# A change to a kernel

A Trainium2 kernel in Tile. Each change is traced through the code before it is run; then its result is given, and at the end why.

## The inputs

From the reference program:

~~~python
D_MODEL = 1024
BATCH = 1
SEQ = 2048
DEPTH = 1
HEAD_DIM = 64
MIX_WIDTH = D_MODEL
ATTN_HEADS = 6
ATTN_KV_HEADS = 2
ATTN_GROUP = ATTN_HEADS // ATTN_KV_HEADS
ATTN_WIDTH = ATTN_HEADS * HEAD_DIM
ATTN_KV_WIDTH = ATTN_KV_HEADS * HEAD_DIM
WINDOW = 128
BLOCK_Q = 128
N_BUCKETS = 32
MAX_EXACT = N_BUCKETS // 2
MAX_DISTANCE = WINDOW
RWKV_HEADS = 6
RWKV_HEAD_DIM = 64
RWKV_WIDTH = RWKV_HEADS * RWKV_HEAD_DIM
D_DECAY_LORA = 32
D_AAA_LORA = 32
D_MV_LORA = 16
D_GATE_LORA = 64
RWKV_SHIFT_COLS = 3 * RWKV_WIDTH + D_DECAY_LORA + D_AAA_LORA + D_GATE_LORA
MEM_TOKENS = 256
MEM_HEADS = 4
MEM_WIDTH = MIX_WIDTH - ATTN_WIDTH - RWKV_WIDTH
IN_BASE = ATTN_WIDTH + 2 * ATTN_KV_WIDTH + RWKV_SHIFT_COLS + MEM_WIDTH
D_FF = 2816
CONV_WIDTH = 3
EPS = 1e-6
GN_EPS = 64e-5
L2_EPS = 1e-12
kernel_name = "hybrid_swa_rwkv7_memory_convffn"
~~~

The reference program's inputs, by name, type and shape:

~~~text
x: float32 [1, 2048, 1024]
mem: float32 [1, 256, 1024]
rel_bias: float32 [32, 6]
mix_norm_g: float32 [1, 1024]
w_in: float32 [1, 1024, 2176]
w_in_vres: float32 [0, 1024, 16]
attn_q_norm: float32 [1, 64]
attn_k_norm: float32 [1, 64]
attn_sinks: float32 [1, 6]
rwkv_mu: float32 [1, 1280]
rwkv_mu_vres: float32 [0, 16]
rwkv_w0: float32 [1, 384]
rwkv_w2: float32 [1, 32, 384]
rwkv_a0: float32 [1, 384]
rwkv_a2: float32 [1, 32, 384]
rwkv_v0: float32 [0, 384]
rwkv_v2: float32 [0, 16, 384]
rwkv_g2: float32 [1, 64, 384]
rwkv_k_k: float32 [1, 384]
rwkv_k_a: float32 [1, 384]
rwkv_r_k: float32 [1, 6, 64]
rwkv_ln_w: float32 [1, 384]
rwkv_ln_b: float32 [1, 384]
mem_norm_g: float32 [1, 1024]
w_mem_kv: float32 [1, 1024, 512]
mem_q_norm: float32 [1, 64]
mem_k_norm: float32 [1, 64]
w_out: float32 [1, 1024, 1024]
ffn_norm_g: float32 [1, 1024]
w_up: float32 [1, 1024, 5632]
conv_w: float32 [1, 3, 5632]
conv_b: float32 [1, 5632]
w_down: float32 [1, 2816, 1024]
~~~

## The kernel

This version passes the check below. Parts that the changes do not touch are left out, as marked.

~~~python
import heapq
import math
import re
from contextlib import ExitStack, contextmanager
import numpy as np
import concourse.bass as bass
from concourse import mybir
F32 = mybir.dt.float32
F32R = mybir.dt.float32r
I32 = mybir.dt.int32
AF = mybir.ActivationFunctionType
ALU = mybir.AluOpType
AX = mybir.AxisListType
PSUM = bass.MemoryType.PSUM
P = 128
SEQ = 2048
D = 1024
KC = D // P
NT = SEQ // P
BLK = 512
NB = SEQ // BLK
TPB = BLK // P
NIN = 17
FF = 2816
NFC = FF // P
HALF = 2 * BLK
STAGES = ((0, 4), (8, 4), (16, 3))
C0 = math.exp(-0.5)
NEG = -1.0e30
CST = {}
# ... lines 31 to 34 left out
CSTW = _off
PPC = {}
# ... lines 37 to 41 left out
PPW = _off
CH_Q, CH_KA, CH_VA, CH_R, CH_K, CH_V, CH_L, CH_M = 0, 3, 4, 5, 8, 11, 14, 15
ORDER = [14, 8, 5, 9, 6, 10, 7, 3, 11, 12, 13, 4, 0, 1, 2, 15, 16]
class View:
    def __init__(self, t, path, shape, box, dt):
        self.t, self.path, self.shape, self.box, self.dt = t, path, tuple(shape), box, dt
    def _to(self, step, shape, box=None, dt=None):
        return View(self.t, self.path + (step,), shape, box or self.box, dt or self.dt)
    def __getitem__(self, idx):
        idx = idx if isinstance(idx, tuple) else (idx,)
        shape, box = [], []
        for d, n in enumerate(self.shape):
            i = idx[d] if d < len(idx) else slice(None)
            if isinstance(i, slice):
                r = range(n)[i]
                shape.append(len(r))
                box.append((r[0], r[-1] + 1))
            else:
                box.append((i, i + 1))
        return self._to(("__getitem__", (idx if len(idx) > 1 else idx[0],), {}), shape, None if self.path else tuple(box))
    def rearrange(self, pat, **kw):
        lhs, rhs = ([g.strip("()").split() for g in re.findall(r"\([^)]*\)|\S+", s)] for s in pat.split("->"))
        size = dict(kw)
        for g, n in zip(lhs, self.shape):
            free = [x for x in g if x not in size]
            for x in free:
                size[x] = n // math.prod(size[y] for y in g if y != x)
        return self._to(("rearrange", (pat,), kw), [math.prod(size[x] for x in g) for g in rhs])
    def bitcast(self, dt):
        return self._to(("bitcast", (dt,), {}), self.shape, dt=dt)
    def unsqueeze(self, i):
        return self._to(("unsqueeze", (i,), {}), self.shape[:i] + (1,) + self.shape[i:])
    def broadcast_to(self, shape):
        return self._to(("broadcast_to", (shape,), {}), shape)
    def ap(self, off, pattern):
        return self._to(("ap", (off, pattern), {}), [n for _, n in pattern])
    def real(self):
        r = self.t.made()
        for f, a, k in self.path:
            r = bass.AP(r.tensor, r.offset + a[0], a[1]) if f == "ap" else getattr(r, f)(*a, **k)
        return r
class Tile_:
    def __init__(self, pool, shape, dt, name, tag, bufs):
        self.pool, self.shape, self.dt, self.name, self.tag, self.bufs = pool, shape, dt, name, tag, bufs
        self.log, self.users, self.obj = [], [], None
    def made(self):
        if self.obj is None:
            kw = {} if self.tag is None else {"tag": self.tag}
            self.obj = self.pool.obj.tile(self.shape, self.dt, name=self.name, bufs=self.bufs, **kw)
        return self.obj
class Pool_:
    def __init__(self, name, bufs, space=None, side=None):
        self.name, self.bufs, self.space, self.side = name, bufs, space, side
        self.rings, self.users, self.obj = {}, [], None
    def tile(self, shape, dt, name, tag=None, bufs=None):
        t = Tile_(self, shape, dt, name, tag, bufs or self.bufs)
        return View(t, (), shape, tuple((0, n) for n in shape), dt)
class Op:
    __slots__ = ("eng", "fn", "a", "k", "dur", "lat", "deps", "succ", "n", "ready", "start", "end", "low", "level", "order", "head", "boost")
class Recorder:
    ENG = ("tensor", "vector", "scalar", "gpsimd", "sync")
    LAT = {"tensor": dict(tensor=0, vector=197, scalar=197, gpsimd=224, sync=200),
# ... lines 104 to 106 left out
    def __init__(self):
        self.ops, self.pools, self.stacks, self.barrier = [], [], {}, {}
        self.boost = 0
        for e in self.ENG:
            setattr(self, e, Engine_(self, e))
    def pool(self, name, bufs, space=None, side=None):
        p = Pool_(name, bufs, space, side)
        self.pools.append(p)
        p.op = self.barrier[space] = self._mark("open", p, [self.barrier[space]] if space in self.barrier else [])
        self.stacks.setdefault((space, side), []).append(p)
        return p
    def close(self, p):
        assert self.stacks[p.space, p.side].pop() is p
        self.barrier[p.space] = self._mark("close", p, [self.barrier[p.space]] + p.users)
    def _mark(self, fn, p, deps):
        o = self._op(None, fn, (p,), {}, 0, 0)
        o.deps, o.order = set(deps), True
        return o
    def _op(self, eng, fn, a, k, dur, lat):
        o = Op()
        o.eng, o.fn, o.a, o.k, o.dur, o.lat, o.order = eng, fn, a, k, dur, lat, False
        o.boost = self.boost
        o.deps, o.n, o.succ, o.head = set(), len(self.ops), [], None
        self.ops.append(o)
        return o
    def add(self, eng, fn, a, k):
        outs = [v for v in (k.get("out"), k.get("accum_out")) if v is not None] or [a[0]]
        ins = [v for v in list(a) + list(k.values()) if isinstance(v, View) and not any(v is w for w in outs)]
        outs = [v for v in outs if isinstance(v, View)]
        dur, lat = cost(eng, fn, a, k)
        o = self._op(eng, fn, a, k, dur, lat)
        for v, w in [(v, False) for v in ins] + [(v, True) for v in outs]:
            t = v.t
            o.deps.add(t.pool.op)
            if not t.users:
                t.pool.rings.setdefault(t.tag or t.name, []).append(t)
            box = v.box if t.pool.space != PSUM else tuple((0, n) for n in t.shape)
            keep = []
            for p, b, pw in t.log:
                if (w or pw) and p is not o and all(x0 < y1 and y0 < x1 for (x0, x1), (y0, y1) in zip(b, box)):
                    o.deps.add(p)
                    if w and all(y0 <= x0 and x1 <= y1 for (x0, x1), (y0, y1) in zip(b, box)):
                        continue
                keep.append((p, b, pw))
            keep.append((o, box, w))
            t.log = keep
            if not t.users or t.users[-1] is not o:
                t.users.append(o)
                t.pool.users.append(o)
        return o
    @contextmanager
    def group(self, whole=False):
        n = len(self.ops)
        yield
        for o in self.ops[n + 1:]:
            o.head = self.ops[n]
            if whole:
                o.head.deps.update(d for d in o.deps if d.n < n)
    def slots(self):
        for p in self.pools:
            for tag, ring in p.rings.items():
                held = []
                for t in ring:
                    if len(held) == t.bufs:
                        q = min(held, key=lambda q: q.users[-1].n)
                        assert q.users[-1].n < t.users[0].n, (p.name, tag, t.name)
                        held.remove(q)
# ... lines 174 to 178 left out
    def delay(self, o, s):
        if o.order or s.order:
            return 0
        return o.lat + 2000 + SLACK if o.lat else self.LAT[o.eng][s.eng]
    def order(self):
        self.slots()
        for o in self.ops:
            for d in o.deps:
                d.succ.append(o)
        best, out = None, self.ops
        for k in range(PASSES):
            follower = {}
            for o in reversed(out):
                o.level = o.dur + max((s.level + self.delay(o, s) for s in o.succ), default=0)
                o.level += o.boost
                if k and o.eng in CHAINED:
                    if o.eng in follower:
                        o.level = max(o.level, o.dur + follower[o.eng].level)
                    follower[o.eng] = o
            for o in self.ops:
                if o.head:
                    o.level = o.head.level
            out = self.run()
            end = max(o.end for o in out)
            if best is None or end < best[0]:
                best = end, out, [(o.start, o.end, o.ready) for o in out]
        for o, (o.start, o.end, o.ready) in zip(*best[1:]):
            pass
        return best[1]
    def run(self):
# ... lines 209 to 215 left out
        def release(o):
            o.ready = 0.0
            for d in o.deps:
# ... lines 219 to 222 left out
                else:
                    t = d.end + (900 + SLACK if d.lat else self.LAT[d.eng][o.eng])
                o.ready = max(o.ready, t)
            if o.eng is None:
                o.start = o.end = o.ready
                out.append(o)
                follow(o)
            else:
                heapq.heappush(soon[o.eng], (o.ready, o.n, o))
        def follow(o):
            for s in o.succ:
                left[s] -= 1
                if left[s] == 0:
                    release(s)
        for o in ops:
            if not o.deps:
                release(o)
        while True:
            best = None
            for e in self.ENG:
# ... lines 243 to 246 left out
                else:
                    continue
                if best is None or t < best[0]:
                    best = (t, e)
            if best is None:
                break
            t, e = best
            while soon[e] and soon[e][0][0] <= t:
                o = heapq.heappop(soon[e])[2]
                heapq.heappush(now[e], (-o.level, o.n, o))
            o = heapq.heappop(now[e])[2]
            if soon[e] and o.dur > 150:
                c = min((c for c in soon[e] if c[0] < t + min(WAIT, o.dur) and c[2].level > o.level), default=None)
                if c:
                    heapq.heappush(now[e], (-o.level, o.n, o))
# ... lines 262 to 264 left out
            if o.lat:
                free[e] = t + (max(o.dur, DMAQ * o.lat) if e == "sync" else o.dur)
                hw = max(hw, t) + 475
                dma = max(dma, hw + 650) + o.lat
                o.end = dma + (500 if e == "gpsimd" else 0)
            else:
                o.end = free[e] = t + o.dur
            out.append(o)
            follow(o)
        assert len(out) == len(ops)
        return out
    def emit(self, tc):
        nc, open_ = tc.nc, {}
        real = lambda v: v.real() if isinstance(v, View) else v
        out = self.out = self.order()
        with tc.manual_schedule():
            for o in out:
                if o.eng is None:
                    p = o.a[0]
                    if o.fn == "open":
                        kw = {k: v for k, v in (("space", p.space), ("side", p.side)) if v is not None}
                        open_[p] = tc.tile_pool(name=p.name, bufs=p.bufs, reuse_waits="tile", **kw)
                        p.obj = open_[p].__enter__()
                    else:
                        open_.pop(p).__exit__(None, None, None)
                else:
                    getattr(getattr(nc, o.eng), o.fn)(*map(real, o.a), **{k: real(v) for k, v in o.k.items()})
        return open_
class Engine_:
    def __init__(self, rec, name):
        self.rec, self.name = rec, name
    def __getattr__(self, fn):
        return lambda *a, **k: self.rec.add(self.name, fn, a, k)
WAIT = 100
SLACK = 1500
WR = 4
WS = 3
WA = 3
WBB = 3
TB = 3
UB = 3
PASSES = 1
BOOST = 0
COL64 = 65
DMAQ = 1
WB = (2, 3)
OPB = 2
CHAINED = ("tensor",)
def cost(eng, fn, a, k):
    out = k["out"] if "out" in k else a[0]
    n = math.prod(out.shape[1:])
    vecs = sum(isinstance(k.get(v), View) for v in ("scalar", "scalar1", "scalar2", "bias", "scale", "accum_out"))
    src = [v for v in (k.get("in_"), k.get("in0"), k.get("in1")) if isinstance(v, View)]
    psum = any(v.t.pool.space == PSUM for v in src + [out] if isinstance(v, View))
    if fn == "dma_start":
        v = out if isinstance(out, View) else k["in_"]
        size = max(4 * math.prod(v.shape), 20000)
        return (1050, size / 360) if eng == "gpsimd" else (60, size / 360)
    if eng == "tensor":
        if fn == "transpose":
            return 109, 0
        m, c = math.prod(a[1].shape[1:]), math.prod(a[2].shape[1:])
        if out.box[0][0] >= 64:
            return COL64, 0
        if a[1].dt == F32R:
            return max(c / 2.4, m / 1.2) + 14, 0
        return 2 * (max(c / 1.2, m / 1.2) + 2), 0
    if fn in ("reduce_max", "reduce_sum"):
        n = math.prod(k["in_"].shape[1:])
    if eng == "gpsimd":
        if k.get("op") == ALU.pow:
            return 300 + 165 * n, 0
        return (150 + 2.1 * n if fn == "tensor_tensor" else 122 + 0.6 * n), 0
    if eng == "scalar":
        return (50 if psum else 93) + 93 * vecs + n / 1.2, 0
    if fn in ("tensor_scalar", "tensor_copy") and not psum:
        n /= 2
    return 62 + 67 * vecs + n / 0.96 + (7 if fn == "tensor_tensor" else 0), 0
class K:
    def __init__(self, ctx, tc, a, out):
        self.ctx, self.tc, self.a, self.out = ctx, tc, a, out
        self.nc = self.rec = Recorder()
    def consts(self):
        nc, tc, a = self.nc, self.tc, self.a
        p = self.rec.pool("const", 1)
        self.cp = p
        c = p.tile([P, CSTW], F32, name="cst")
# ... lines 352 to 354 left out
        pp = p.tile([P, PPW], F32, name="pp")
        nc.sync.dma_start(out=pp, in_=a["pp"])
        self.pp = {n: pp[:, o:o + w] for n, (o, w) in PPC.items()}
        self.ident = self.c["ident"]
        self.mh = self.cp.tile([P, 10], F32, name="mh")
        nc.vector.memset(self.mh, -0.5)
        self.one = self.cp.tile([P, 1], F32, name="one")
        nc.vector.memset(self.one, 1.0)
    def bcast(self, tile, vec, n):
        self.nc.sync.dma_start(out=tile, in_=bass.AP(vec.tensor, 0, [[0, P], [1, n]]))
    def setup(self, p, r):
        nc, a = self.nc, self.a
        v = nc.vector
        self.lnw = p.tile([P, 384], F32, name="lnw")
        self.bcast(self.lnw, a["rwkv_ln_w"], 384)
        self.lnb = p.tile([P, 384], F32, name="lnb")
        self.bcast(self.lnb, a["rwkv_ln_b"], 384)
        self.sink = p.tile([P, 6], F32, name="sink")
        self.bcast(self.sink, a["attn_sinks"], 6)
        self.w2 = p.tile([98, 384], F32R, name="w2")
        self.a2 = p.tile([96, 384], F32R, name="a2")
        self.g2 = [p.tile([P, 384], F32R, name=f"g2{n}") for n in "hl"]
        sel = self.c["sel"]
        for dst, src, n in ((self.w2, a["w2p"], 98), (self.a2, a["a2p"], 96)):
            raw, hi, lo = [r.tile([P, 384], F32R if k else F32, name="uv", bufs=4)[0:n] for k in range(3)]
# ... lines 380 to 384 left out
        raw = r.tile([P, 384], F32, name="uv", bufs=4)
# ... lines 386 to 388 left out
        self.nkk = p.tile([P, 3], F32, name="nkk")
        v.tensor_scalar(out=self.nkk, in0=pp["k_k"], scalar1=-1.0, scalar2=None, op0=ALU.mult)
        self.hka = p.tile([P, 3], F32, name="hka")
        v.tensor_scalar(out=self.hka, in0=pp["k_a"], scalar1=0.5, scalar2=None, op0=ALU.mult)
        self.oka = p.tile([P, 3], F32, name="oka")
        v.tensor_scalar(out=self.oka, in0=pp["k_a"], scalar1=-0.5, scalar2=1.0, op0=ALU.mult, op1=ALU.add)
        self.ha0 = p.tile([P, 3], F32, name="ha0")
        v.tensor_scalar(out=self.ha0, in0=pp["a0"], scalar1=0.5, scalar2=None, op0=ALU.mult)
        self.ga = p.tile([P, 1], F32, name="ga")
        v.scalar_tensor_tensor(out=self.ga, in0=pp["gq"], scalar=0.125, in1=pp["gk"], op0=ALU.mult, op1=ALU.mult)
        self.gm = p.tile([P, 1], F32, name="gm")
        v.scalar_tensor_tensor(out=self.gm, in0=pp["gmq"], scalar=0.125, in1=pp["gmk"], op0=ALU.mult, op1=ALU.mult)
        self.om = p.tile([P, 10], F32, name="om")
        v.tensor_scalar(out=self.om, in0=pp["mu"], scalar1=-1.0, scalar2=1.0, op0=ALU.mult, op1=ALU.add)
        self.carry = [p.tile([P, 10], F32, name=f"carry{n}") for n in range(2)]
        nc.vector.memset(self.carry[0], 0.0)
        self.rsb = p.tile([P, NT, 10], F32, name="rsb")
        self.bon = p.tile([P, NT, 6], F32, name="bon")
    def setup_b(self, p):
        nc = self.nc
        self.S = [p.tile([P, 3, P], F32, name=f"S{i}") for i in range(2)]
        self.ND = [p.tile([P, 3, P], F32, name=f"ND{i}") for i in range(1)]
        self.TD = p.tile([P, 3, P], F32, name="TD")
        self.X = [p.tile([64, 12, 64], F32, name=f"X{i}") for i in range(2)]
        for t in self.S + self.ND + [self.TD] + self.X:
            nc.gpsimd.memset(t, 0.0)
    def bias_table(self, ps, p):
        nc, a, ts = self.nc, self.a, p["t"]
        rb = p["x"].tile([33, 6], F32, name="rb", bufs=1)
        nc.vector.memset(rb[32:33], 1.0)
        nc.sync.dma_start(out=rb[0:32], in_=a["rel_bias"])
        oh = p["r"].tile([33, 384], F32, name="oh", tag="bkt", bufs=4)
        nc.sync.dma_start(out=oh, in_=a["oneh"])
        t = ps.tile([P, 512], F32, name="pb", tag="ip")
        nc.tensor.matmul(t[0:6, 0:384], rb, oh, start=True, stop=True)
        s = p["r"].tile([6, 384], F32, name="bs", tag="bkt", bufs=4)
        nc.vector.tensor_copy(out=s, in_=t[0:6, 0:384])
        d = self.dp.tile([6, 384], F32, name="bias_d")
        nc.sync.dma_start(out=d, in_=s)
        ex = p["r"].tile([P, P], F32, name="ex", tag="bkt", bufs=4)
        nc.sync.dma_start(out=ex, in_=a["exch"])
        yield
        for q in range(3):
            tb = p["r"].tile([P, 2, 256], F32, name="tb", tag="ar", bufs=2)
            nc.sync.dma_start(out=tb, in_=d.ap(2 * q * 384, [[1, P], [384, 2], [1, 256]]))
            t = ps.tile([P, 512], F32, name="pb2", tag="ip")
            nc.tensor.matmul(t, ex, tb.rearrange("p h k -> p (h k)"), start=True, stop=True)
            o = p["r"].tile([P, 512], F32, name="tbo", tag="ar", bufs=2)
            nc.vector.tensor_copy(out=o, in_=t)
            self.later(self.dbias[:, q * 512:(q + 1) * 512], o)
    def split_in(self, raw, hi, lo):
        self.nc.scalar.copy(out=hi, in_=raw)
        self.nc.vector.tensor_tensor(out=lo, in0=raw, in1=hi.bitcast(F32), op=ALU.subtract)
        return hi, lo
    def piece(self, wp, src, q, n=(4, 4), raw=None, pre="w"):
        if raw is None:
            raw = wp.tile([P, 512], F32, name=pre + "raw", bufs=n[0])
        self.nc.sync.dma_start(out=raw, in_=src[:, q * 512:(q + 1) * 512])
        return self.split_in(raw, *(wp.tile([P, 512], F32R, name=pre + k, bufs=n[1]) for k in ("hi", "lo")))
    def weights(self, wp, src, n=(4, 4), pre="w"):
        return [self.piece(wp, src, q, n, None, pre) for q in range(2)]
    def later(self, o, i):
        self.nc.sync.dma_start(out=o, in_=i)
    def rms(self, xt, xp, junk):
        nc = self.nc
        ss = xp.tile([P, 1], F32, name="ss", bufs=4)
        nc.scalar.activation(out=junk, in_=xt, func=AF.Square, accum_out=ss)
        nc.vector.tensor_scalar(out=ss, in0=ss, scalar1=1.0 / D, scalar2=1e-6, op0=ALU.mult, op1=ALU.add)
        rs = xp.tile([P, 1], F32, name="rs", bufs=8)
        nc.gpsimd.tensor_tensor(out=rs, in0=ss, in1=self.mh[:, 0:1], op=ALU.pow)
        return rs
    def x_rms(self, p, src):
        xt = p["x"].tile([P, D], F32, name="xt", bufs=2)
        self.nc.sync.dma_start(out=xt, in_=src)
        return self.rms(xt, p["x"], self.tp.tile([P, D], mybir.dt.bfloat16, name="vt", tag="vt", bufs=1))
    def first(self, p, ps, hh, hl):
        nc = self.nc
        g = p["r"].tile([P, 32, 32], F32, name="g0", tag="nb", bufs=1).rearrange("p a b -> p (a b)")
        self.bcast(g, self.a["mix_norm_g"], D)
        for t in range(TPB):
            xt = (p["x"].tile([P, D], F32, name="xt", bufs=2) if t < 2 else
                  p["r"].tile([P, 12, P], F32, name="x0", tag="gmk", bufs=2)
                  .rearrange("p a b -> p (a b)")[:, 0:D])
            nc.sync.dma_start(out=xt, in_=self.a["x"][t * P:(t + 1) * P])
            rs = self.rms(xt, p["x"], self.tp.tile([P, D], mybir.dt.bfloat16, name="vt", tag="vt", bufs=1))
            nc.vector.scalar_tensor_tensor(out=xt, in0=xt, scalar=rs, in1=g, op0=ALU.mult, op1=ALU.mult)
            for q in range(2):
                tp = ps.tile([P, 512], F32, name="tp", tag="ip")
                for k in range(4):
                    kc = 4 * q + k
                    nc.tensor.transpose(tp[:, k * P:(k + 1) * P], xt[:, kc * P:(kc + 1) * P], self.ident)
                k, c = slice(4 * q, 4 * q + 4), slice(t * P, (t + 1) * P)
                self.split_in(tp.rearrange("p (k t) -> p k t", k=4), hh[:, k, c], hl[:, k, c])
    def x_bcast(self, p, ps, rss):
        n = len(rss) * P
        tp = ps.tile([P, 512], F32, name="tps", tag="ip")
        for t, rs in enumerate(rss):
            self.nc.tensor.transpose(tp[:, t * P:(t + 1) * P], rs.broadcast_to([P, P]), self.ident)
        bc = p["x"].tile([P, BLK], F32, name="xb", bufs=1)[:, :n]
        self.nc.scalar.copy(out=bc, in_=tp[:, :n])
        return bc
    def x_scale(self, p, src, bc, g):
        n = bc.shape[1]
        xk = p["x"].tile([P, BLK], F32, name="xk", bufs=3)[:, :n]
        self.nc.sync.dma_start(out=xk, in_=src)
        self.nc.vector.scalar_tensor_tensor(out=xk, in0=xk, scalar=g, in1=bc, op0=ALU.mult, op1=ALU.mult)
        return xk
    def mm3(self, out, lh, ll, rh, rl, first, last):
        nc = self.nc
        nc.tensor.matmul(out, lh, rh, start=first, stop=False)
        nc.tensor.matmul(out, lh, rl, start=False, stop=False)
        nc.tensor.matmul(out, ll, rh, start=False, stop=last)
    def proj(self, ps, w, hh, hl, tag):
        out = ps.tile([P, 512], F32, name="mm", tag=tag)
        with self.rec.group():
            for kc in range(KC):
                s = slice((kc % 4) * P, (kc % 4 + 1) * P)
                wh, wl = w[kc // 4]
                self.mm3(out, wh[:, s], wl[:, s], hh[:, kc], hl[:, kc], kc == 0, kc == KC - 1)
        return out
    def stats(self, ps, sq, out):
        n = out.shape[1]
        tp = ps.tile([P, 512], F32, name="st", tag="ip")[:, 0:n * P]
        for t in range(n):
            self.nc.tensor.transpose(tp[:, t * P:(t + 1) * P], sq[:, t * P:(t + 1) * P], self.ident)
        self.nc.vector.reduce_sum(out=out, in_=tp.rearrange("p (t h d) -> p t h d", t=n, h=2), axis=AX.X)
    def ones_row(self, p):
        nc = self.nc
        ones = p["t"].tile([2, BLK], F32, name="sh", bufs=2)
        nc.vector.memset(ones, 1.0)
        for q in range(NB):
            nc.sync.dma_start(out=self.dlw[96:98, q * BLK:(q + 1) * BLK], in_=ones)
    def memory(self, p, ps):
        nc, a, ts, rp = self.nc, self.a, p["t"], p["r"]
        dv, rec = nc.vector, self.rec
        rec.boost = BOOST
        hs = []
        for q in range(4):
            raw = (p["x"].tile([P, 2, 256], F32, name="xk", bufs=3) if q < 3 else
                   ts.tile([P, 2, 256], F32, name="mk", tag="raw", bufs=2))
            nc.sync.dma_start(out=raw, in_=a["memT"][2 * q * P:2 * (q + 1) * P].rearrange("(k p) t -> p k t", p=P))
            hs.append([ts.tile([P, 2, 256], F32R, name="m", tag=n[q // 2], bufs=2) for n in (("sh", "ks"), ("kp", "tha"))])
# ... lines 531 to 535 left out
            sq = rp.tile([P, 768], F32, name="mq", tag="ar", bufs=2)[:, 0:512] if q else rp.tile([P, 512], F32, name="ma", tag="bk", bufs=1)
# ... lines 537 to 541 left out
        km, vs = rp.tile([P, 2, 256], F32, name="km", tag="rr", bufs=1), []
        def product(c):
            w = [self.piece(p["w"], a["w_mkv"][c], q, WB, ts.tile([P, 512], F32, name="mw", tag="sq", bufs=2) if c == 1 else None)
                 for q in range(2)]
            o = ps.tile([P, 512], F32, name="mm", tag=("mm", "po")[c % 2])[:, 0:256]
            for kc in range(KC):
                q, k = kc // 2, kc % 2
                s = slice((kc % 4) * P, (kc % 4 + 1) * P)
                self.mm3(o, w[kc // 4][0][:, s], w[kc // 4][1][:, s], hs[q][0][:, k], hs[q][1][:, k],
                         kc == 0, kc == KC - 1)
            return o
        os_ = [product(0), product(1)]
        st = ps.tile([P, 512], F32, name="mst", tag="ip")
# ... lines 555 to 557 left out
        r = rp.tile([P, 2], F32, name="mr", tag="mst0", bufs=1)
        dv.tensor_scalar(out=r, in0=st[:, 0:2], scalar1=1.0 / D, scalar2=1e-6, op0=ALU.mult, op1=ALU.add)
        rs = rp.tile([P, 2], F32, name="ms", tag="mst1", bufs=1)
        nc.gpsimd.tensor_tensor(out=rs, in0=r, in1=self.mh[:, 0:2], op=ALU.pow)
        bc = self.x_bcast(p, ps, [rs[:, t:t + 1] for t in range(2)])
        for c in range(4):
            o = os_[c] if c < 2 else product(c)
            if c > 1:
                vs.append(rp.tile([P, 256], F32, name="mr", tag="bkt", bufs=4))
            dv.tensor_tensor(out=km[:, c] if c < 2 else vs[-1], in0=o, in1=bc, op=ALU.mult)
        rec.boost = 0
        yield
        r2s = []
        for c in range(2):
            sq = rp.tile([P, 256], F32, name="msq", tag="ar", bufs=2)
            nc.scalar.activation(out=sq, in_=km[:, c], func=AF.Square)
            s = rp.tile([P, 2, 2], F32, name="mst", tag=f"mst{c}", bufs=1)
            self.stats(ps, sq, s)
            r2s.append(s)
            tp = ps.tile([P, 512], F32, name="tpm", tag="ip")
            for t in range(2):
                nc.tensor.transpose(tp[:, t * P:(t + 1) * P], vs[c][:, t * P:(t + 1) * P], self.ident)
            v = rp.tile([P, 256], F32, name="mv", tag="bkt", bufs=4)
# ... lines 581 to 589 left out
    def load_kv(self, kv):
        nc = self.nc
        self.bias = kv.tile([P, 6, 256], F32, name="bias")
        nc.sync.dma_start(out=self.bias.rearrange("p h k -> p (h k)"), in_=self.dbias)
        km = kv.tile([P, 2, 2, 2, 256], F32R, name="km")
        for r in range(2):
            nc.sync.dma_start(out=km[64 * r:64 * r + 64].bitcast(F32).rearrange("p a b c k -> p (a b c) k"),
                                in_=self.dkm.rearrange("a b (c d) k -> d (a b c) k", d=64))
        self.km = km
        self.vm = kv.tile([P, 2, 256], F32, name="vm")
        nc.sync.dma_start(out=self.vm, in_=self.dvm)
    def rstd2(self, p, sums, n, mean, sfx=""):
        nc = self.nc
        s = p["t"].tile([P, TPB, 2], F32, name="s2" + sfx, bufs=2)
        if mean:
            nc.vector.tensor_scalar(out=s[:, :n], in0=sums, scalar1=1.0 / 64, scalar2=1e-6, op0=ALU.mult, op1=ALU.add)
        else:
            nc.vector.tensor_scalar(out=s[:, :n], in0=sums, scalar1=1e-24, scalar2=None, op0=ALU.max)
        r = p["t"].tile([P, TPB, 2], F32, name="r2" + sfx, bufs=2)
        nc.gpsimd.tensor_tensor(out=r[:, :n], in0=s[:, :n], in1=self.mh[:, 0:2 * n].rearrange("p (a b) -> p a b", b=2),
                                op=ALU.pow)
        return r
    def rsqrt(self, pool, x, n):
        dv = self.nc.vector
        i = pool.tile([P, n], I32, name="rq_i", bufs=2)
        y = pool.tile([P, n], F32, name="rq_y", bufs=2)
        t = pool.tile([P, n], F32, name="rq_t", bufs=2)
        h = pool.tile([P, n], F32, name="rq_h", bufs=2)
# ... lines 618 to 620 left out
        for _ in range(3):
# ... lines 622 to 625 left out
    def spread(self, p, ps, r2, n):
        nc = self.nc
        w = p["t"].tile([P, TPB, P], F32, name="wide", tag="vt", bufs=1)
        nc.vector.tensor_copy(out=w[:, :n].rearrange("p t (h d) -> p t h d", h=2),
                              in_=r2[:, :n].unsqueeze(3).broadcast_to([P, n, 2, 64]))
        bc = ps.tile([P, 512], F32, name="bc", tag="ip")
        for t in range(n):
            nc.tensor.transpose(bc[:, t * P:(t + 1) * P], w[:, t], self.ident)
        return bc
    def ip(self, p, ps, side, x_done):
# ... lines 636 to 638 left out
        hh = p["h"].tile([P, KC, BLK], F32R, name="hh")
        hl = p["h"].tile([P, KC, BLK], F32R, name="hl")
        def x_trans(b):
            for kc in range(KC):
                xk = self.x_scale(p, a["xT"][kc * P:(kc + 1) * P, b * BLK:(b + 1) * BLK], bcs[b], self.pp["gx"][:, kc:kc + 1])
                self.split_in(xk, hh[:, kc], hl[:, kc])
        bcs, rss = {}, []
        def ahead(g, q):
            if g + 1 < len(seq):
                w.setdefault(g + 1, []).append(self.piece(p["w"], a["w_ip"][seq[g + 1][1]], q, WB))
# ... lines 649 to 679 left out
    def halves(self, pool, x, n=BLK):
        return self.split_in(x, *(pool.tile([P, BLK], F32R, name=s, bufs=1)[:, :n] for s in ("qhi", "qlo")))
    def post(self, b, c, o, p, ps):
        nc, a, dv, ts = self.nc, self.a, self.nc.vector, p["t"]
        t0 = b * TPB
        def store(dst, i, src):
            self.later(dst[t0:t0 + TPB, :, i, :].rearrange("t p c -> p t c"),
                       src.rearrange("p (t c) -> p t c", t=TPB))
        def stat(sq):
            s = ts.tile([P, TPB, 2], F32, name="sx", bufs=3)
            self.stats(ps, sq, s)
            return s
        if CH_R <= c <= CH_L:
# ... lines 693 to 697 left out
            r1 = ts.tile([P, BLK], F32, name="raw", bufs=2)
            nc.scalar.activation(out=r1, in_=o, func=AF.Copy, scale=om)
            nc.scalar.copy(out=new, in_=o[:, BLK - 1:BLK])
            s = ts.tile([P, BLK], F32, name=name, bufs=2)
            dv.scalar_tensor_tensor(out=s[:, 1:], in0=o[:, 0:BLK - 1], scalar=mu, in1=r1[:, 1:], op0=ALU.mult, op1=ALU.add)
            dv.scalar_tensor_tensor(out=s[:, 0:1], in0=old, scalar=mu, in1=r1[:, 0:1], op0=ALU.mult, op1=ALU.add)
        if c == CH_L:
# ... lines 705 to 713 left out
            self.lo = ts.tile([96, BLK], F32R, name="lo3", bufs=1)
# ... lines 715 to 718 left out
        if CH_K <= c < CH_V:
            pa = ps.tile([P, 512], F32, name="pa", tag="ip")
            nc.tensor.matmul(pa, self.a2[:, j * P:(j + 1) * P], self.lo, start=True, stop=True)
            th = ts.tile([P, BLK], F32, name="tha", bufs=2)
            nc.scalar.activation(out=th, in_=pa, func=AF.Tanh, scale=0.5, bias=self.ha0[:, j:j + 1])
            kf = ts.tile([P, BLK], F32, name="kp", bufs=2)
# ... lines 725 to 728 left out
            sq = ts.tile([P, BLK], F32, name="sq", bufs=2)
# ... lines 730 to 738 left out
        elif CH_R <= c < CH_K:
            store(self.drk, j, s)
            rk = ts.tile([P, BLK], F32, name="sq", bufs=2)
# ... lines 742 to 745 left out
        elif c == CH_KA:
            ka = ts.tile([P, BLK], F32, name="sh", bufs=2)
            dv.tensor_copy(out=ka, in_=o)
            sq = ts.tile([P, BLK], F32, name="sq", bufs=2)
# ... lines 750 to 759 left out
        elif CH_V <= c < CH_L or c == CH_VA:
            if c == CH_VA:
                j = 3
                s = ts.tile([P, BLK], F32, name="sh", bufs=2)
                nc.scalar.copy(out=s, in_=o)
            yield
            tp = ps.tile([P, 512], F32, name="tpv", tag="ip")
            for t in range(TPB):
                nc.tensor.transpose(tp[:, t * P:(t + 1) * P], s[:, t * P:(t + 1) * P], self.ident)
            vt = ts.tile([P, BLK], F32, name="vt", tag="vt", bufs=1)
            if j < 3:
                heads = lambda x: x.rearrange("p (t h d) -> p t h d", t=TPB, h=2)
                mean = ts.tile([P, TPB, 2], F32, name="vm", bufs=2)
# ... lines 773 to 776 left out
                bv = ts.tile([P, BLK], F32, name="sh", bufs=2)
# ... lines 778 to 789 left out
        else:
            i = c if c < 3 else c - CH_M + 3
            sq = ts.tile([P, BLK], F32, name="sq", bufs=2)
# ... lines 793 to 804 left out
    def load_a(self, i, p):
        nc, at = self.nc, p["a"]
        q = at.tile([P, 2, 5, P], F32R, name="dq", bufs=1)
        k = at.tile([P, 2, 4, P], F32R, name="ka", bufs=1)
# ... lines 809 to 814 left out
        va = at.tile([P, P], F32, name="va", bufs=2)
        nc.sync.dma_start(out=va, in_=self.dv[i * P:(i + 1) * P, 384:512])
        return q, k, va
    def load_w2(self, i, p, st):
        if i % 2 == 0:
            lw = p["r"].tile([98, 2 * P], F32R, name="lw", bufs=2)
            self.nc.sync.dma_start(out=lw.bitcast(F32), in_=self.dlw[:, i * P:(i + 2) * P])
            for k in range(2):
                st["lw", i + k] = lw[:, k * P:(k + 1) * P]
    def load_r(self, i, p, st):
        nc, rp = self.nc, p["r"]
        rr = rp.tile([P, 12, P], F32, name="rr", bufs=1)
        nc.sync.dma_start(out=rr, in_=self.drk[i])
        st["rr", i] = rr
    def load_c(self, i, p, st):
        nc, rp = self.nc, p["r"]
        uvs = []
        for c in range(2):
            uv = rp.tile([P, 384], F32, name="uv", bufs=4)
            nc.sync.dma_start(out=uv[64:128], in_=self.dv[i * P + 64 * c:i * P + 64 * c + 64, 0:384])
            uvs.append(uv)
        st["uv", i] = uvs
    def load_n(self, i, p, st):
        nc, rp = self.nc, p["r"]
        lgd = rp.tile([P, P], F32R, name="lgd", bufs=1)
        nc.sync.dma_start(out=lgd.bitcast(F32), in_=self.dlg[:, i * P:(i + 1) * P])
        bv = rp.tile([P, 384], F32, name="bv", bufs=1)
        nc.sync.dma_start(out=bv, in_=self.dbv[i * P:(i + 1) * P])
        st["lr", i] = lgd, bv
    def attention(self, p, ps):
        nc, dv, at = self.nc, self.nc.vector, p["a"]
        small = lambda name, n: at.tile([P, n], F32, name=name, bufs=2)
        va = None
        for i in range(NT):
# ... lines 849 to 853 left out
            def logits(out, c, hh, ks, lo):
                for w in range(2):
                    nc.tensor.matmul(out[:, lo:], q[:, hh, c], ks(w), start=w == 0, stop=w == 1,
                                     skip_group_check=True)
            def window(hh):
                lg = at.tile([P, 3, 256], F32, name="lg", bufs=3)
                for js in ((0, 1), (2,)):
                    pl = ps.tile([P, 512], F32, name="pl", tag="ip")
# ... lines 862 to 883 left out
            def values(hh, lg, po):
                for w in ws:
                    tp = ps.tile([P, 512], F32, name="tpa", tag="ip")
                    for j in range(3):
                        nc.tensor.transpose(tp[:, j * P:(j + 1) * P], lg[:, j, w * P:(w + 1) * P], self.ident)
                    pt = at.tile([P, 512], F32, name="pt", bufs=2)
                    nc.scalar.copy(out=pt[:, :384], in_=tp[:, :384])
                    nc.tensor.matmul(po[64 * hh:64 * hh + 64, :384], vts[w][:, 64 * hh:64 * hh + 64], pt[:, :384],
                                     start=w == ws[0], stop=w == 1, skip_group_check=True)
            def memory(j):
                pl = ps.tile([P, 512], F32, name="plm", tag="ip")
# ... lines 895 to 900 left out
                e = at.tile([P, 3, 256], F32, name="em", tag="lg", bufs=3)
# ... lines 902 to 908 left out
            def mem_values(j, e, pm):
                tp = ps.tile([P, 512], F32, name="tpm2", tag="ip")
# ... lines 911 to 914 left out
                pt = at.tile([P, 512], F32, name="ptm", tag="pt", bufs=2)
# ... lines 916 to 922 left out
            def finish(o, n, first):
                cat = at.tile([P, 3, P], F32, name="cat", bufs=1)
                nc.scalar.copy(out=cat[:, :n], in_=o[:, :n * P].rearrange("p (j t) -> p j t", j=n))
                self.later(self.dcat[i][:, first:first + n], cat[:, :n])
# ... lines 927 to 932 left out
            po = ps.tile([P, 512], F32, name="po", tag="po")
# ... lines 934 to 938 left out
            pm = ps.tile([P, 512], F32, name="pm", tag="po")
# ... lines 940 to 943 left out
    def rwkv_front(self, i, p, ps, st):
# ... lines 945 to 948 left out
        pz = ps.tile([P, 512], F32, name="pz", tag="f")
        nc.tensor.matmul(pz[:, :384], lw, self.w2, start=True, stop=True)
        sg = rp.tile([P, 384], F32, name="sg", tag="ysq", bufs=1)
        nc.scalar.activation(out=sg, in_=pz[:, :384], func=AF.Tanh, scale=0.5)
        dv.tensor_scalar(out=sg, in0=sg, scalar1=0.5, scalar2=0.5, op0=ALU.mult, op1=ALU.add)
        pc = ps.tile([P, 512], F32, name="pc", tag="f")
        for j in range(3):
            nc.tensor.matmul(pc[:, j * 130:(j + 1) * 130], sg[:, j * P:(j + 1) * P], self.c["tri"], start=True, stop=True)
        ep = rp.tile([P, 3, 2, 65], F32, name="ep", bufs=1)
        em = rp.tile([P, 3, 2, 65], F32, name="em_", bufs=1)
# ... lines 959 to 961 left out
        gam = rp.tile([P, 2, 3], F32, name="gam", bufs=5)
        f["gam"] = gam
        el = rp.tile([P, 3], F32, name="el", bufs=3)
# ... lines 965 to 971 left out
    def rwkv_front_g(self, i, f, p, ps, st):
# ... lines 973 to 976 left out
        f["ar"] = ar = rp.tile([P, 3, 2, 2, 64], F32, name="ar", bufs=2)
        bk = rp.tile([P, 3, 2, 2, 64], F32, name="bk", bufs=1)
# ... lines 979 to 985 left out
        f["gm"] = gm = rp.tile([P, 12, P], F32, name="gmk", bufs=2)
        mk = self.c["mask"].unsqueeze(1).broadcast_to([P, 3, P])
        for c in range(2):
            gv = gm[:, 6 * c:6 * c + 6].rearrange("p (j h) t -> p h j t", h=2)
            pgs = [ps.tile([P, 512], F32, name="pg", tag="f") for _ in range(2)]
# ... lines 991 to 999 left out
        for c in range(2):
            bkt = rp.tile([P, 384], F32, name="bkt", bufs=4)
            f["bkt"].append(bkt)
            tp = ps.tile([P, 512], F32, name="tpb", tag="f")
# ... lines 1004 to 1006 left out
        nbd = self.dp.tile([24, 1024], F32, name=f"nbd{i}")
# ... lines 1008 to 1010 left out
        nb = rp.tile([96, 32, 32], F32, name="nb", bufs=1)
# ... lines 1012 to 1016 left out
        x = rp.tile([96, 8, 32], F32, name="xinv", bufs=2)
        nc.scalar.copy(out=x, in_=self.c["x0"][0:96].rearrange("p (j t) -> p j t", j=8))
        tmp = rp.tile([96, 8, 32], F32, name="xtmp", bufs=1)
# ... lines 1020 to 1024 left out
        xbd = self.dp.tile([96, 256], F32, name=f"xbd{i}")
        nc.sync.dma_start(out=xbd, in_=x.rearrange("p j t -> p (j t)"))
        f["xbd"] = xbd
    def rwkv_front_b(self, i, f, p, ps, st):
        nc, dv = self.nc, self.nc.vector
        rp, xbd = p["r"], f["xbd"]
        xa = rp.tile([P, 6, 32], F32, name="xa", bufs=2)
# ... lines 1032 to 1037 left out
        xT = rp.tile([P, 3, 32], F32, name="xT", bufs=2)
        dv.transpose(out=xT.rearrange("p a b -> p (a b)"), in_=xa[:, 0:3].rearrange("p a b -> p (a b)"))
        nd, td = self.ND[0], self.TD
        p1 = ps.tile([P, 512], F32, name="p1", tag="ch")
# ... lines 1042 to 1047 left out
        px = ps.tile([P, 512], F32, name="px", tag="ch")
# ... lines 1049 to 1054 left out
    def rwkv_chain(self, i, f, p, ps, st):
# ... lines 1056 to 1058 left out
        y = rp.tile([P, 384], F32, name="y", bufs=1)
        for c in range(2):
# ... lines 1061 to 1063 left out
            xt, qa = f["xt"][:, 6 * c:6 * c + 6], rp.tile([64, 384], F32, name="qa", bufs=1)
            pq = ps.tile([P, 512], F32, name="pq", tag="ch")
# ... lines 1066 to 1073 left out
            pu = ps.tile([P, 512], F32, name="pu", tag="ch")
# ... lines 1075 to 1081 left out
            if n < 2 * NT - 1:
                pS = ps.tile([P, 512], F32, name="pS", tag="ch")
# ... lines 1084 to 1099 left out
    def rwkv_norm(self, i, f, p, ps, st):
# ... lines 1101 to 1104 left out
        sq = rp.tile([P, 384], F32, name="ysq", bufs=1)
        nc.scalar.activation(out=sq, in_=y, func=AF.Square)
        s2 = rp.tile([P, 6], F32, name="s2", bufs=3)
# ... lines 1108 to 1115 left out
        pg = ps.tile([P, 512], F32, name="pgt", tag="ch")
# ... lines 1117 to 1119 left out
        tp = ps.tile([P, 512], F32, name="tpy", tag="ch")
        for j in range(3):
            nc.tensor.transpose(tp[:, j * P:(j + 1) * P], y[:, j * P:(j + 1) * P], self.ident)
        cat = rp.tile([P, 384], F32, name="catb", tag="ysq", bufs=1)
        nc.scalar.copy(out=cat, in_=tp[:, :384])
        self.later(self.dcat[i][:, 3:6], cat.rearrange("p (j t) -> p j t", j=3))
    def outproj(self, p, ps):
        nc, a, dv, op = self.nc, self.a, self.nc.vector, p["o"]
        ch = op.tile([P, KC, BLK], F32R, name="ch", bufs=1)
        cl = op.tile([P, KC, BLK], F32R, name="cl", bufs=1)
        for b in range(NB):
            col = slice(b * BLK, (b + 1) * BLK)
            for kc in range(KC):
                raw = op.tile([P, TPB, P], F32, name="cr", bufs=3)
                nc.sync.dma_start(out=raw, in_=self.dcat[b * TPB:(b + 1) * TPB, :, kc, :].rearrange("t p c -> p t c"))
                self.split_in(raw.rearrange("p t c -> p (t c)"), ch[:, kc], cl[:, kc])
            ss = op.tile([P, BLK], F32, name="ss", bufs=1)
            for m in range(KC):
                xk = op.tile([P, BLK], F32, name="xk", bufs=3)
# ... lines 1139 to 1142 left out
                sq = op.tile([P, BLK], F32, name="sq", bufs=2) if m else ss
# ... lines 1144 to 1146 left out
            st = ps.tile([P, 512], F32, name="st2", tag="mm")
            for t in range(TPB):
                nc.tensor.matmul(st[:, t:t + 1], ss[:, t * P:(t + 1) * P], self.one, start=True, stop=True)
            s = op.tile([P, TPB], F32, name="s", bufs=2)
            dv.tensor_scalar(out=s, in0=st[:, 0:TPB], scalar1=1.0 / D, scalar2=1e-6, op0=ALU.mult, op1=ALU.add)
            r = op.tile([P, TPB], F32, name="r", bufs=2)
            nc.gpsimd.tensor_tensor(out=r, in0=s, in1=self.mh[:, 0:TPB], op=ALU.pow)
            tp = ps.tile([P, 512], F32, name="tpr", tag="mm")
            nc.tensor.transpose(tp[0:TPB, 0:P], r, self.ident)
            rt = op.tile([TPB, P], F32, name="rt", bufs=2)
            nc.scalar.copy(out=rt, in_=tp[0:TPB, 0:P])
            nc.sync.dma_start(out=self.drs[b], in_=rt)
    def combined(self, lo, hi, tile):
        dv = self.nc.vector
        b11, b12, b21, b22 = lo[:, :BLK], lo[:, BLK:], hi[:, :BLK], hi[:, BLK:]
        t1, t2, t4 = (tile() for _ in range(3))
        dv.tensor_tensor(out=t1, in0=b12, in1=b11, op=ALU.subtract)
        dv.tensor_tensor(out=t2, in0=b22, in1=t1, op=ALU.subtract)
        dv.tensor_tensor(out=b12, in0=b22, in1=b12, op=ALU.subtract)
        dv.tensor_tensor(out=t4, in0=b21, in1=t2, op=ALU.subtract)
        return b11, b21, t2, t1, b12, b22, t4
    def to_dram(self, dst, lo, hi, tile):
        for m, t in enumerate(self.combined(lo, hi, tile)):
            self.nc.sync.dma_start(out=dst[m], in_=t)
    def from_dram(self, slots, nk, src, tile):
        for m, (h, l) in enumerate(slots):
            for k in range(nk):
                t = tile()
                self.nc.sync.dma_start(out=t, in_=src(k)[m])
                self.split_in(t, h[:, k], l[:, k])
# ... lines 1177 to 1189 left out
    def operands(self, w1, w2, src):
        raw = []
        for i in range(2):
            for q in range(2):
                v = src(i, q)
                r = w1.tile([P, 512], F32, name="wraw", bufs=WR)[:, :v.shape[-1]]
# ... lines 1196 to 1199 left out
        def sub(x, y, op=ALU.subtract):
            t = w1.tile([P, 512], F32, name="ws", bufs=WS)[:, :m]
            self.nc.vector.tensor_tensor(out=t, in0=x, in1=y, op=op)
            return t
        def put(x, w, n):
            return self.split_in(x, *(w.tile([P, 512], F32R, name="w" + k, bufs=n)[:, :m] for k in ("hi", "lo")))
# ... lines 1206 to 1214 left out
    def seven(self, ps, w, slots, nk, use):
        x, y, z = (ps.tile([P, BLK], F32, name="u" + t, tag=t) for t in ("f", "ch", "ip"))
        for i, o in enumerate((x, z, x, y, x, y, x)):
            (wh, wl), (h, l) = next(w), slots[i]
            with self.rec.group():
                for k in range(nk):
                    s = slice(k * P, (k + 1) * P)
                    for m, (a, b) in enumerate(((wh, h), (wh, l), (wl, h))):
                        self.nc.tensor.matmul(o, a[:, s], b[:, k], start=i in (0, 1, 3) and k + m == 0,
                                              stop=k == nk - 1 and m == 2, skip_group_check=True)
            use(i, o)
    def ffn_up(self, j, slots, w1, w2, up, ps):
# ... lines 1227 to 1230 left out
        us = [up.tile([P, HALF + 2], F32, name="ub", bufs=UB) for _ in cs]
# ... lines 1232 to 1235 left out
        def use(i, o):
            if i in (0, 2, 3):
                k[i] = up.tile([P, BLK], F32, name="kt", bufs=TB)
                nc.scalar.copy(out=k[i], in_=o)
            if i == 1:
                dv.tensor_tensor(out=us[0][:, lo], in0=o, in1=k[0], op=ALU.add)
            elif i == 4:
                dv.tensor_tensor(out=us[1][:, hi], in0=o, in1=k[3], op=ALU.add)
            elif i == 5:
                dv.tensor_tensor(out=us[0][:, hi], in0=o, in1=k[2], op=ALU.add)
            elif i == 6:
                nc.scalar.copy(out=us[1][:, lo], in_=o)
        self.seven(ps, self.operands(w1, w2, lambda i, q: a["w_up"][cs[i]][:, q * 512:(q + 1) * 512]), slots, 4, use)
        r = []
        for u, c in zip(us, cs):
            dv.tensor_copy(out=self.ucar[:, c], in_=u[:, HALF:])
            uc = up.tile([P, HALF], F32, name="uc", bufs=5)
# ... lines 1253 to 1261 left out
    def ffn_down(self, i, k0, nk, slots, w1, w2, ps, acc):
        lo, hi = slice(0, BLK), slice(BLK, HALF)
        m1, m2 = acc[:, i], acc[:, i + 4]
        to = [(m1[:, lo],), (m1[:, lo],), (m1[:, hi],), (m2[:, hi],), (m2[:, hi],), (m1[:, hi],), (m2[:, lo],)]
        def use(s, o):
            for c in to[s]:
                self.nc.vector.tensor_tensor(out=c, in0=o, in1=c, op=ALU.add)
        self.seven(ps, self.operands(w1, w2, lambda c, q: self.a["w_down"][i + 4 * c][:, (k0 + nk * q) * P:(k0 + nk * (q + 1)) * P]),
                   slots, nk, use)
    def feed_forward(self, ps):
        rec, pool, nc = self.rec, self.rec.pool, self.nc
        up = pool("fu", 1, side="right")
        self.ucar = up.tile([P, 2 * NFC, 2], F32, name="ucar")
# ... lines 1275 to 1277 left out
        short = lambda: up.tile([P, BLK], F32, name="tt", bufs=4)
        wide = lambda name: up.tile([P, HALF], F32, name="uc", bufs=5)
        back = lambda: tr.tile([P, BLK], F32, name="tr")
# ... lines 1281 to 1294 left out
        acc = ap.tile([P, KC, HALF], F32, name="acc")
# ... lines 1296 to 1309 left out
    def run(self):
        tc, rec = self.tc, self.rec
        self.dp = dp = rec.pool("dram", 1, space=bass.MemoryType.DRAM)
        self.dq = dp.tile([NT, 2, 2, 64, 5, P], F32, name="dq_")
        self.dk = dp.tile([NT, 64, 2, 2, P], F32, name="dk_")
        self.dbv = dp.tile([SEQ, 384], F32, name="dbv_")
        self.drk = dp.tile([NT, P, 12, P], F32, name="drk_")
        self.dv = dp.tile([SEQ, 512], F32, name="dv_")
        self.dlw = dp.tile([98, SEQ], F32, name="dlw_")
        self.dlg = dp.tile([P, SEQ], F32, name="dlg_")
        self.dcat = dp.tile([NT, P, KC, P], F32, name="dcat_")
        self.dbias = dp.tile([P, 1536], F32, name="dbias_")
        self.dkm = dp.tile([2, 2, P, 256], F32, name="dkm_")
        self.dvm = dp.tile([P, 2, 256], F32, name="dvm_")
        self.dx2 = dp.tile([KC, P, SEQ], F32, name="dx2_")
        self.drs = [dp.tile([TPB, P], F32, name=f"drs{b}") for b in range(NB)]
        self.dg = [[dp.tile([7, P, BLK], F32, name=f"dg{h}_{k}") for k in range(NFC // 2)] for h in range(2)]
        self.dh = [dp.tile([7, P, BLK], F32, name=f"dh{k}") for k in range(4)]
# ... lines 1328 to 1330 left out
        p1 = p["p1"] = pool("p1", 1)
# ... lines 1332 to 1334 left out
        class Tagged:
            def tile(s_, shape, dt, name, tag):
                return pss[tag].tile(shape, dt, name=name, tag=tag)
# ... lines 1338 to 1371 left out
        def side(g):
            for _ in range(starts.get(g, 0)):
                next(rw, None)
            if atn and (g - 52) * 72 // 16 >= 0:
                for _ in range((g - 51) * 72 // 16 - (g - 52) * 72 // 16):
                    next(atn[0], None)
# ... lines 1378 to 1380 left out
        def x_done():
            rec.close(p["x"])
            p["kv"] = pool("kv", 1)
            self.load_kv(p["kv"])
            p["a"] = pool("a", 2)
            atn.append(self.attention(p, ps))
# ... lines 1387 to 1391 left out
        for _ in rw:
# ... lines 1393 to 1400 left out
        self.slots = [[hp.tile([P, 4, BLK], F32R, name=f"h2{k}{i}") for k in "hl"] for i in range(7)]
        wide = lambda name: rp.tile([P, HALF], F32, name=name, bufs=1 if name == "bc" else 2)
        for k, r in self.normalised(0, wide):
            for (h, l), t in zip(self.slots, self.combined(*r, lambda: rp.tile([P, BLK], F32, name="tt", bufs=3))):
# ... lines 1405 to 1411 left out
def consts_np():
    f = np.float32
    c = np.zeros((P, CSTW), f)
    def put(n, m):
        o, w = CST[n]
        c[:m.shape[0], o:o + m.shape[1]] = m
# ... lines 1418 to 1426 left out
    put("mask", np.tile(np.concatenate([s < t, s <= t], 1).astype(f), (2, 1)))
# ... lines 1428 to 1436 left out
def onehot_np():
    o = np.zeros((33, 384), np.float32)
    for m in range(384):
        dist = 255 - m
        if 0 <= dist < 128:
            bk = dist if dist < 16 else min(31, 16 + int(math.log(dist / 16.0) / math.log(8.0) * 16))
            o[bk, m] = 1
        else:
            o[32, m] = NEG
    return o
def layout(i):
# ... lines 1448 to 1469 left out
    def put(n, m):
        o, wd = PPC[n]
        pp[:, o:o + wd] = m.reshape(P, wd)
# ... lines 1473 to 1477 left out
    for n, k in (("gq", "attn_q_norm"), ("gk", "attn_k_norm"), ("gmq", "mem_q_norm"), ("gmk", "mem_k_norm")):
        put(n, np.tile(g[k][0], 2)[:, None])
# ... lines 1480 to 1488 left out
def build(tc, a, out, **kw):
    with ExitStack() as ctx:
        K(ctx, tc, a, out).run(**kw)
def kernel(**inputs):
# ... lines 1493 to 1497 left out
    a = {k: nc.dram_tensor(k + "_in", v.shape, mybir.dt.from_np(v.dtype), kind="ExternalInput").ap()
         for k, v in arrays.items()}
    out = nc.dram_tensor("out0", (D, SEQ), F32, kind="ExternalOutput").ap()
# ... lines 1501 to 1505 left out
~~~

## The check

Each version is built for the chip and then run in the instruction-level simulator with its race detector on. The run must end, and the outputs must be finite and agree with the reference within bounds. A version can fail by a data race, a semaphore race, a deadlock, NaN or inf, wrong values, a read of memory that it has not written, or a refusal by the build. The simulator fills memory that was never written with NaN and refuses most reads of bytes that still belong to an earlier tile. Tile gives a tile its slot at its first write; tiles of one tag take their slots in the order in which the code first writes them, while other ready work may be reordered; a deadlock over slots is found when the kernel is built.

## Change 1, to the kernel above

~~~diff
--- before.py
+++ after.py
@@ -273,10 +273,19 @@
             follow(o)
         assert len(out) == len(ops)
         return out
+    def spin(self, nc, o, gap):
+        v = o.a[0]
+        (p0, p1), (c0, c1) = v.box
+        n = min(c1 - c0, P)
+        t = v.t.made()[p0:p1, c0:c0 + n]
+        a, b = self.warm.real()[:, 0:p1 - p0], self.warm.real()[:, 0:n]
+        for _ in range(int(min(gap, 2500) * 0.8 / (n / 0.6 + 4))):
+            nc.tensor.matmul(t, a, b, start=True, stop=True, skip_group_check=True)
     def emit(self, tc):
         nc, open_ = tc.nc, {}
         real = lambda v: v.real() if isinstance(v, View) else v
         out = self.out = self.order()
+        last = 0.0
         with tc.manual_schedule():
             for o in out:
                 if o.eng is None:
@@ -288,6 +297,10 @@
                     else:
                         open_.pop(p).__exit__(None, None, None)
                 else:
+                    if o.eng == "tensor":
+                        if self.warm and (o.fn == "transpose" or o.k["start"]):
+                            self.spin(nc, o, o.start - last)
+                        last = o.end
                     getattr(getattr(nc, o.eng), o.fn)(*map(real, o.a), **{k: real(v) for k, v in o.k.items()})
         return open_
 class Engine_:
@@ -355,7 +368,7 @@
         pp = p.tile([P, PPW], F32, name="pp")
         nc.sync.dma_start(out=pp, in_=a["pp"])
         self.pp = {n: pp[:, o:o + w] for n, (o, w) in PPC.items()}
-        self.ident = self.c["ident"]
+        self.ident = self.rec.warm = self.c["ident"]
         self.mh = self.cp.tile([P, 10], F32, name="mh")
         nc.vector.memset(self.mh, -0.5)
         self.one = self.cp.tile([P, 1], F32, name="one")
~~~

### Trace

1. The diff, hunk by hunk.
   - `spin`: emits extra fp32 matmuls into the PSUM tile of the coming op, at rows `p0:p1` and columns `c0:c0+n`, n ≤ 128. Both operands are slices of `self.warm`.
   - `emit`: `last = 0.0`. Before each tensor op that is a transpose or has `start` true, it calls `self.spin(nc, o, o.start - last)`, then sets `last = o.end`.
   - `consts`: `self.rec.warm` becomes the `ident` view of `cst`.
   - No new tile, tag, DMA or hand semaphore. The recorder does not log the added matmuls.

2. Python names and shapes. `K.__init__` sets `self.nc = self.rec = Recorder()`, so `self.rec.warm` lands on the object whose `emit` runs. `View` defines neither `__len__` nor `__bool__`, so `if self.warm` is true. Every printed matmul passes `start=` by keyword and its output as `a[0]`; every printed tensor transpose passes its output as `a[0]` too. Every printed PSUM tile is `[P, 512]`, so the unpack `(p0, p1), (c0, c1) = v.box` sees two pairs. Matmuls in left-out lines cannot be checked here.

3. Operand legality. For `po[64 * hh:64 * hh + 64, :384]` with hh=1: box (64,128),(0,384), n=128, `a` is `[128, 64]`, `b` is `[128, 128]`, output is 64 partitions from 64. For `tp[0:TPB, 0:P]`: `a` is `[128, 4]`, output 4 rows × 128. For `st[:, t:t + 1]`: n=1, output 128×1. For `pc[:, j * 130:(j + 1) * 130]`, j=2: columns 260 to 387. Each output is fp32, in PSUM, within one 2 KiB bank, with fp32 operands in SBUF. All are of a form the TensorEngine takes.

4. Counts. At n=128 the divisor is 128/0.6+4 = 217.3. The count is int(gap·0.8/217.3): zero below a gap of about 272 ns, and 9 at the cap of 2500. At n=1 the divisor is 5.67, giving up to 352 small matmuls. A zero or negative gap gives an empty range.

5. Does the junk destroy an accumulation? The PSUM page of the Trainium skill says a `first_mm` matmul clears the bits of the whole bank over the quadrants it writes, then overwrites. In `mm3`, only kc=0's first matmul has start true, so the spins precede it and the real one clears and overwrites. Later members have `start=False` and get no spin between them. In `seven`, x is started at i=0 and continues at i=2, 4, 5 (on y) and 6 with start false; z starts at i=1 and y at i=3. Spins before i=1 hit z's tile and those before i=3 hit y's. Neither is x's tile, so x's running sum keeps its bits. Where box and written region agree, the spin clears only what the real start clears anyway.

6. Two half-tiles: `values` accumulates `po` rows 0–63 and 64–127 with starts at `w == ws[0]`. A spin for hh=1 writes rows 64–127 only, quadrants 2 and 3. The hh=0 sum in quadrants 0 and 1 is untouched.

7. Does the box always equal the written region? `__getitem__` passes `None if self.path else tuple(box)`, and `_to` uses `box or self.box`. A second slice therefore keeps the first slice's box. In `stats`, `tp = ps.tile(...)[:, 0:n * P]`, then `tp[:, t * P:(t + 1) * P]`. For n=4, t=1: real columns 128–255, but box columns 0–511, so the spin targets columns 0–127. Those hold the t=0 transpose, not yet reduced. One spin there would put identity values into the statistics. This is the serious candidate, and it rests on the gap.

8. Gap between transposes of one `stats`. All read `sq` and write one PSUM tile. `add` widens every PSUM box to the whole tile, so t=1 depends on t=0; tensor-to-tensor latency is `tensor=0`. `sq` and `ident` were already available for t=0. Thus t=1's ready time is at most t=0's end, the time at which the engine becomes free. If the engine picks it, the gap is 0; if it picks another tensor op, `last` moves to that op's end while t=1 remains ready. Idling with ready work arises in the printed code only in the `o.dur > 150` branch, where each single wait is bounded by `min(WAIT, o.dur)`, with WAIT = 100; a transpose costs 109, so t=1 once picked does not wait there. A gap of 100 gives int(80/217.3) = 0. The same holds for t=2 and t=3. Lines 262 to 264 are left out; on the printed lines the count stays 0. For t=0 a spin can occur, into columns 0–127 before anything is there, and t=0 overwrites them.

9. The other second slice: `out[:, lo:]` in `logits`. If `out` is a slice of `pl` and lo is positive, a spin could write columns below lo of that slice's own region, which the real matmul never fills. Its callers, and whether a reader touches those columns, are left out; no overwrite of a finished result can be shown. Elsewhere (`x_bcast`, `spread`, `first`, `tpv`, `tpa`, `tpy`) the tile is sliced once, so the box is exact even when operands arrive late, as the `rs` values in `x_bcast` may.

10. Slot and ordering. A spin becomes the first writer of the tile just before the op that was the first writer, at the same place in the tensor stream. Slot order within a tag is thus unchanged, and the wait for the previous holder moves onto the spin. It adds no wait on later work, so no cycle arises. Tile traces each spin like any matmul and orders readers on VectorE and ScalarE against it. Between spin and real op, both are TensorE writes; the TensorE page says matmuls start and complete in program order. The PSUM page's exception concerns different row tiles of one tiling mode; the spin uses all 128 rows, sharing row groups with any following op.

11. Who writes `ident` before the first spin? The `cst` load is in left-out lines 352 to 354. The recorder does not know that a spin reads `cst`, so a tensor op without `ident` could in principle be emitted before the load. The first tensor work needs loaded and processed data: `first` transposes need `ident` itself, memory products need `memT`, weights and splits, and `bias_table` needs `rel_bias` and `oneh`. The `cst` load sits above the first block's whole chain in `level`, which favours an early slot on sync. Once it is emitted, Tile makes the spin wait for its completion. The exact order is not printed, so a small doubt remains.

12. Lifetime of `ident`. The const pool is opened through `self.rec.pool("const", 1)`. A close ahead of the FFN matmuls would leave spins using the tile after its pool has closed, since they are not in `p.users`. No printed line closes it, and `emit` returns `open_`, a dictionary of pools still open. On the printed lines it lives through the last matmul.

13. Values. Identity times identity is finite, and each exact-box spin region is rewritten by the real op before a reader. No NaN path appears.

14. Weighing. The riskiest new access is the spin of a twice-sliced output in `stats`, which would overwrite t=0's columns. It is closed by the zero tensor-to-tensor latency with whole-tile PSUM dependencies, plus the transposes' cost of 109, which keeps them out of the `o.dur > 150` branch, so the gap stays below the 272 ns that one spin needs. Next come the unseen load order of `cst` (would be G) and unseen twice-sliced outputs (would be F). Neither is shown to fail, so a pass is forecast.

Verdict before the run: it passes the check (chance of passing: 80 in 100).

### Result

The version read memory that it had not written, or went out of bounds.

~~~text
RuntimeError: Attempt to read data for sbuf tensor cst_162 (id: 37) accessed memory that's uninitialized
~~~

## Trying a fix

Step 11 raised this fault: the message's uninitialized `cst_162` (id 37) is `cst`, likely read by a spin emitted before its load. A repair must hold spins back until `emit` meets an op with `warm` as operand, whose recorded dependency puts the load earlier; the schedule stays.

~~~diff
--- before.py
+++ after.py
@@ -286,5 +286,5 @@
         real = lambda v: v.real() if isinstance(v, View) else v
         out = self.out = self.order()
-        last = 0.0
+        last, loaded = 0.0, False
         with tc.manual_schedule():
             for o in out:
@@ -299,5 +299,6 @@
                 else:
                     if o.eng == "tensor":
-                        if self.warm and (o.fn == "transpose" or o.k["start"]):
+                        loaded = loaded or any(v is self.warm for v in o.a)
+                        if loaded and (o.fn == "transpose" or o.k["start"]):
                             self.spin(nc, o, o.start - last)
                         last = o.end
~~~

The printed transposes pass `self.ident`, the same object as `warm`, so `loaded` turns true only at an op that the recorder places after the `cst` load; Tile then makes each spin wait for that load. No tile or semaphore is added. The remaining risk is a fault the first one hid: a spin into a twice-sliced output, as in `stats` or `logits`, where left-out lines may leave a gap. A pass is the likelier outcome. Chance of passing: 77 in 100.

The patched version passed the check.

The run confirms that holding spins back until an op with `warm` as operand removes the refused read; the patched version was not run on a chip. The patch cures the fault without new waits and gives up spins before that first op. Holding spins back is one repair and not the only one: a recorded dependency of the first tensor op on the `cst` load would also put the load ahead. Which op the refused spin preceded is not shown, and that the load of `ident` is a recorded write to `cst` rests on lines 352 to 354, which are left out. `spin` still takes `v.box`, wrong for twice-sliced outputs; the pass shows no harm from it, but proves no general safety.

## Why change 1 failed

Tile orders a read added in `emit` after a writer that was emitted earlier. Here that was certain only where a recorded dependency of the next op, or of an op emitted before it, puts the writer ahead. Before the change, ops with `self.ident` recorded that operand, so the load came first.

On a chip (not run), the early products look harmless: the following start op overwrites them, as the PSUM page states for `first_mm`.

The trace in hindsight. Step 11 asked the right question, then closed it with likelihood. Level only ranks ops on one engine; no printed dependency joins the `cst` load to matmuls on `rb`, `oh` or `memT` data. Those operands do not need `ident`, so listing them showed the danger and not a protection.

Steps 1 and 11 had already seen the missing edge: `add` builds `deps` from recorded operands, and `spin` calls `nc.tensor.matmul` directly. Step 4 computed the counts correctly but never applied them to the first op, where `last = 0.0` makes the gap large. Step 2 accepted `if self.warm` as true without noting that this makes it useless as a readiness guard. Step 13's claim that the product of the identities is finite holds only once `cst` has been loaded. Step 14 ranked the `stats` question above this one; the patched version keeps that `v.box` code and passes.

To carry over. When instructions are added at emission time, outside the recorder, check that each operand's writer is sure to be emitted earlier, for example by a recorded dependency, direct or through other ops, of the next op or of one emitted before it. Priority or a Python handle being set does not force it.
